# A change to a kernel

A Trainium2 kernel in raw Bass. Each change is traced through the code before it is run; then its result is given, and at the end why.

## The inputs

From the reference program:

~~~python
D_MODEL = 1024
BATCH = 1
SEQ = 512
DEPTH = 1
D_MIX = 2 * D_MODEL
D_POOL = D_MIX // 2
D_MLSTM = D_MIX - D_POOL
POOL_WINDOWS = (2, 4, 8, 16)
N_POOL_GROUPS = len(POOL_WINDOWS)
POOL_GROUP_DIM = D_POOL // N_POOL_GROUPS
N_HEADS = 4
HEAD_DIM = D_MLSTM // N_HEADS
QKV_BLOCK = 4
N_QKV_BLOCKS = D_MLSTM // QKV_BLOCK
CONV_WIDTH = 5
CHUNK = 128
N_DIRS = 2
EPS = 1e-6
NEG_INF = -1e30
DEPTH_2 = 2
N_MIXERS = 2
HEAD_DIM_2 = 64
ROPE_THETA = 10000.0
NORM_EPS = 1e-6
NSA_HEADS = 16
NSA_KV_HEADS = 4
CMP_LEN = 32
CMP_STRIDE = 16
CMP_HIDDEN = 256
SLC_LEN = 64
SLC_TOPK = 16
WIN_LEN = 512
FORCE_BONUS = 1e4
SLC_Q_CHUNK = 16
NSA_IN_DIM = NSA_HEADS * HEAD_DIM_2 + 6 * NSA_KV_HEADS * HEAD_DIM_2 + 3 * NSA_HEADS
SWA_HEADS = 16
SWA_KV_HEADS = 2
SWA_WINDOW = 128
SWA_IN_DIM = SWA_HEADS * HEAD_DIM_2 + 2 * SWA_KV_HEADS * HEAD_DIM_2
Q_BLOCK = 128
D_FF = 2816
CONV_WIDTH_2 = 3
N_A = (DEPTH_2 + 1) // 2
N_B = DEPTH_2 // 2
_drawn_inputs = setup_inputs
def setup_inputs(seed=0):
    out = dict(first_inputs(seed))
    for name, value in second_inputs(seed + 1).items():
        if name != "x":
            out[name + "_2"] = value
    return out
def setup_inputs(seed=0):
    import zlib
    import numpy as np
    out = dict(_drawn_inputs(seed))
    spreads = {}
    factors = {'conv_b': 3.187,
     'nsa_cmp_pe_2': 6.799,
     'nsa_gate_b_2': 3.787,
     'swa_b_qkv_2': 2.982,
     'swa_sinks_2': 59.28,
     'swa_b_o_2': 23.921,
     'ffn_conv_b_2': 3.977,
     'norm_mix_2': 6.056,
     'norm_ffn_2': 2.712,
     'norm_final_2': 7.768}
    for name, (base, spread) in spreads.items():
        noise = np.random.default_rng([zlib.crc32(name.encode()), seed]).standard_normal(out[name].shape)
        drawn = base * np.exp(spread * noise) if base else spread * noise
        out[name] = __import__('jax').numpy.asarray(drawn.astype(out[name].dtype))
    for name, factor in factors.items():
        out[name] = (out[name] * factor).astype(out[name].dtype)
    return out
~~~

## The kernel

This version passes the check below. Parts that the changes do not touch are left out, as marked.

~~~python
from contextlib import ExitStack
import numpy as np
import concourse.bass as bass
from concourse import mybir
F32 = mybir.dt.float32
F32R = mybir.dt.float32r
BF16 = mybir.dt.bfloat16
ALU = mybir.AluOpType
ACT = mybir.ActivationFunctionType
AX = mybir.AxisListType
P = 128
S = 512
# ... lines 13 to 17 left out
HD = 256
# ... lines 19 to 23 left out
DH = 64
# ... lines 25 to 36 left out
W0, T0, _w, _t = {}, {}, 0, 0
for _name, _n in STAGES:
    W0[_name], T0[_name] = _w, _t
# ... lines 40 to 45 left out
IN_AT = {t: p for p, t in enumerate(IN_ORDER)}
# ... lines 47 to 65 left out
def last_in_bank(bank, stage, n):
    return max((T0[stage] + j for j in range(n) if BANK[T0[stage] + j] == bank), default=-1)
XST = [("in", 8), ("wo_pool", 8), ("wo_m", 8), ("nsa", 8), ("gu0", 8), ("down0", FT),
       ("swa", 8), ("gu1", 8), ("down1", FT)]
X0, _x = {}, 0
for _name, _n in XST:
    X0[_name] = _x
    _x += _n
COLS, _c = {}, 0
for _name, _n in [("g_in", 8), ("g_out", 8), ("pool_scale", 8), ("conv_w", 40), ("conv_b", 8), ("mh", 8),
                  ("skip", 8), ("b_gates", 1), ("g_mix0", 8), ("g_mix1", 8), ("g_ffn0", 8), ("g_ffn1", 8),
                  ("g_fin", 8), ("b_q", 8), ("b_k", 1), ("b_v", 1), ("b_o", 8), ("fcw0", 3 * FT), ("fcw1", 3 * FT),
                  ("fcb0", FT), ("fcb1", FT), ("pe_k", 32), ("pe_v", 32)]:
    COLS[_name] = _c
    _c += _n
NCOL = _c
NROW = 64
LOW_PARTS = [7, 8, 9, 10]
MERGED = {"nsa_o": 3 * KT, "swa_o": NT * KT + 3 * KT}
MERGED_PARTS = {"nsa_o": (6, 7), "swa_o": (0, 6)}
# ... lines 86 to 93 stand in the diff
    return range(max(i - 1, 0), i + 1) if swa else range(i + 1)
OUT_DVE = 6
class Steps:
    def __init__(self, eng, sem):
        self.eng, self.sem, self.n, self.off = eng, sem, 0, 0
    def mark(self, ins):
        ins.then_inc(self.sem, 1)
        self.n += 1
        return self.n
    def wait(self, n=None):
        self.eng.wait_ge(self.sem, self.off + (self.n if n is None else n))
def build(nc, a):
    with ExitStack() as ctx:
        def sb(name, shape, dt=F32):
            return ctx.enter_context(nc.sbuf_tensor("sb_" + name, shape, dt))
        def sem(name):
            return ctx.enter_context(nc.semaphore(name))
        R = sb("resid", [P, KT, S])
        XH = sb("x_hi", [P, KT, S], F32R)
# ... lines 113 to 118 left out
        ident = sb("ident", [P, P])
# ... lines 120 to 125 left out
        PS = ctx.enter_context(nc.psum_tensor("ps", [P, 8, S], F32))
# ... lines 127 to 130 left out
        def carve(at, *shape):
            n = int(np.prod(shape))
            v = arena[:, at:at + n]
# ... lines 134 to 144 left out
        H = carve(o_u, NT, 1024)
# ... lines 146 to 161 left out
        ACOL = carve(o_nm + S, 8, DH)
# ... lines 163 to 177 left out
        VS, VW = carve(o + 10240, NT, NG, DH), carve(o + 11264, NT, NG, DH)
# ... lines 179 to 183 left out
        PE_ = carve(o1 + 8192, 2, 2, S)
        PT_ = carve(o1 + 10240, 2, 2, S)
        o2 = o1 + 12288
        WB = carve(o1 + 5120, 2, 2, P)
        CW2 = carve(o2, 2, 2, P)
        WN = carve(o2, 2, 2, P)
# ... lines 190 to 192 left out
        BDV = carve(o2 + 1792, 2, 4, DH)
# ... lines 194 to 206 left out
        four = lambda at: small[:, at:at + 16].rearrange("p (v h r) -> p v h r", h=2, r=2)
# ... lines 208 to 231 left out
        freed = sem("freed")
# ... lines 233 to 246 left out
        pooled_ready, sz_ready, pool_mm, yp_ready = sem("pooled_ready"), sem("sz_ready"), sem("pool_mm"), sem("yp_ready")
        k_mm, k_out, vt_mm, vt_out, gate_mm, g16 = (sem(x) for x in ("k_mm", "k_out", "vt_mm", "vt_out", "gate_mm", "g16"))
        qk_mm, qk_out, bdt_ready = sem("qk_mm"), sem("qk_out"), sem("bdt_ready")
        g_placed, f_rest, nm_ready, fm_ready, emt_ready, cols_mm, acol_ready = (
            sem(x) for x in ("g_placed", "f_rest", "nm_ready", "fm_ready", "emt_ready", "cols_mm", "acol_ready"))
        a_ready, yg_ready = sem("a_ready"), sem("yg_ready")
        m_bc, s_mm1, wd_ready, w_exp, p_ready, num_mm, den_ready, fwd_out, bwd_out = (
            sem(x) for x in ("m_bc", "s_mm1", "wd_ready", "w_exp", "p_ready", "num_mm", "den_ready", "fwd_out",
                             "bwd_out"))
        var_ready, hstd, inv_ready, xhat, xhat_last, yt_mm, skip_ready, yc_ready, ym_ready = (
            sem(x) for x in ("var_ready", "hstd", "inv_ready", "xhat", "xhat_last", "yt_mm", "skip_ready", "yc_ready",
                             "ym_ready"))
        kv_ready = sem("kv_ready")
        tok_t, tok_out = sem("tok_t"), sem("tok_out")
        gt_raw, gt_ready = sem("gt_raw"), sem("gt_ready")
        xv_ready = sem("xv_ready")
        xb_ready, hid_mm, hid_ready, cmp_mm, cmp_ready = (
            sem(x) for x in ("xb_ready", "hid_mm", "hid_ready", "cmp_mm", "cmp_ready"))
        cs_mm, cs_arg, cs_exp, cs_norm, cs_t, cs_tout, cs_o, cs_out = (
            sem(x) for x in ("cs_mm", "cs_arg", "cs_exp", "cs_norm", "cs_t", "cs_tout", "cs_o", "cs_out"))
        s_mm, nmax, p_exp, pt_mm, pt_d, pt_a, w_ready, w_copied, o_mm, o_done, merged = (
            sem(x) for x in ("s_mm", "nmax", "p_exp", "pt_mm", "pt_d", "pt_a", "w_ready", "w_copied",
                             "o_mm", "o_done", "merged"))
        o_step = sem("o_step")
        qb_ready, q_scaled = sem("qb_ready"), sem("q_scaled")
        sink_ready = sem("sink_ready")
        q_last = sem("q_last")
        ff_conv, ff_silu, mid_ready, down_mm = sem("ff_conv"), sem("ff_silu"), sem("mid_ready"), sem("down_mm")
        out_done = sem("out_done")
        rstd_spread, rstd_copied, sq_pairs = sem("rstd_spread"), sem("rstd_copied"), sem("sq_pairs")
        block = ctx.enter_context(nc.Block())
        def psum(bank, n=S):
            return PS[:, bank, 0:n]
        def xst(name):
            return X0[name]
        @block.sync
        def _(sp):
            def constants():
                for dst, name in ((wqkv, "wqkv"), (bdm, "bdm"), (poolw, "pool_w"),
                                  (invc, "invc"), (wg, "wg"), (ident[:], "ident"), (rows[:], "rows"),
                                  (masks32, "masks"), (cmask32, "cmask"),
                                  *[(place_w[32 * q:32 * q + 16], "place") for q in range(4)]):
                    sp.dma_start(dst, a[name]).then_inc(consts_in, 16)
            sp.dma_start(R[:, 0, :], a["x"][:, 0, :]).then_inc(x_in[0], 16)
            sp.dma_start(raw[:, 0], a["w"][stored(0)]).then_inc(raw_in[0], 16)
            for k in (2, 4, 6, 7):
# ... lines 293 to 310 left out
        def _(pool):
# ... lines 312 to 314 left out
            step = Steps(pool, o_step)
            def attention_out(stage, units, v0, swa):
# ... lines 317 to 319 left out
                n, groups = (1 if swa else 2), len(units) // (1 if swa else 2)
                for u in range(groups):
                    c, pairs, m, i = units[n * u]
                    t = TO[u % 2][0][:, 0:pairs]
                    at = slice(P * i, P * (i + 1))
                    pool.wait_ge(o_done, v0 + n * u + 1)
                    if not swa:
                        step.mark(nc.gpsimd.tensor_tensor(t, t, CO[:, c:c + pairs, at], ALU.add))
                        pool.wait_ge(o_done, v0 + 2 * u + 2)
                        step.wait()
                        step.mark(nc.gpsimd.tensor_tensor(t, t, TO[u % 2][1][:, 0:pairs], ALU.add))
                        step.wait()
                    for r in range(pairs):
                        step.mark(nc.gpsimd.tensor_copy(XH[:, c + r, at], t[:, r]))
                        step.wait()
                        nc.gpsimd.tensor_tensor(XL[:, c + r, at], t[:, r], XH[:, c + r, at].bitcast(F32), ALU.subtract
                                                ).then_inc(merged, 1)
                    if swa and u in LOW_PARTS:
                        part = LOW_PARTS.index(u)
                        w, ks = W0[stage] + 1, slice(2 * part, 2 * part + 2)
# ... lines 340 to 345 left out
            def gated(js):
                for j in js:
# ... lines 348 to 350 left out
            for w in range(1, NW):
# ... lines 352 to 369 left out
                if w == GATES:
                    nc.gpsimd.tensor_tensor(WH[:, w % SPL, :, DH:DH + 3 * HQ], raw[:, w % RAW, :, 0:3 * HQ],
# ... lines 372 to 381 left out
            for n, k in enumerate(range(OUT_DVE, KT)):
# ... lines 383 to 385 left out
        def _(act):
# ... lines 387 to 391 left out
            nc.scalar.copy(warm, eps)
            def high(w):
# ... lines 394 to 398 left out
                nc.scalar.copy(WH[:, w % SPL], raw[:, w % RAW]).then_inc(hi_made, 1)
# ... lines 400 to 407 left out
            def times_gain(ready, gain, behind=None, order=range(KT)):
                for n, k in enumerate(order):
                    if behind and k < KT - 1:
                        act.wait_ge(x_free, x_left(behind, k))
# ... lines 412 to 418 left out
            for k in range(KT):
                act.wait_ge(x_in[k], 16)
                nc.scalar.mul(XH[:, k], R[:, k], col("g_in", k)).then_inc(xh_ready, 1)
                if k == 0:
                    act.wait_ge(raw_in[0], 16)
                    nc.scalar.copy(WH[:, 0, KT // 2:], raw[:, 0, KT // 2:]).then_inc(w0_rest, 1)
# ... lines 425 to 433 left out
            for j in range(1, 32):
                if j >= 3:
                    high(j + 2)
                if j in (11, 13):
                    n = (j - 11) // 2
                    act.wait_ge(qk_mm, n + 1)
                    nc.scalar.copy(QK[:, 4 * n:4 * n + 4].rearrange("p k a b -> p (k a b)"), psum(7)).then_inc(qk_out, 1)
# ... lines 441 to 451 left out
            for k in range(KT):
                act.wait_ge(yp_ready, k + 1)
                nc.scalar.copy(XH[:, k], SZ[:, k]).then_inc(xh_ready, 1)
            for j in range(KT):
                act.wait_ge(xl_ready, X0["wo_pool"] + j + 1)
                act.wait_ge(k_mm, j + 1)
                nc.scalar.copy(K1[:, j], psum(2 + j % 2)).then_inc(k_out, 1)
# ... lines 459 to 463 left out
            step.mark(nc.scalar.activation(t[64:128], PS[64:128, 6, :], ACT.Abs))
# ... lines 465 to 474 left out
            def forward_out(h, i):
                n = NT * h + i
                act.wait_ge(den_ready, n + 1)
                nc.scalar.activation(H[:, i, HD * h:HD * (h + 1)], PS[:, 2 * (i % 3), 0:HD], ACT.Copy, scale=dn[:, 2:3]
# ... lines 479 to 483 left out
            def decay(h, j):
                act.wait_ge(wd_ready, 2 * (h + 1))
                for d in range(2):
# ... lines 487 to 493 left out
                    if others[1] > others[0]:
                        nc.scalar.activation(w[:, rest:rest + others[1] - others[0]],
                                             PS[:, 6 + d, others[0]:others[1]], ACT.Exp, bias=bias)
# ... lines 497 to 501 left out
            for h in range(HEADS - 1):
# ... lines 503 to 506 left out
                if h == HEADS - 2:
# ... lines 508 to 510 left out
                    for n in range(12):
                        hh = H[:, n % NT, HD * (n // NT):HD * (n // NT + 1)]
                        nc.scalar.activation(hh, hh, ACT.Identity, scale=rv[:, n:n + 1], bias=mb[:, n:n + 1]).then_inc(xhat, 1)
# ... lines 514 to 521 left out
            def gated_high(k):
# ... lines 523 to 527 left out
                nc.scalar.copy(XH[:, k], MZ[:, k]).then_inc(xh_ready, 1)
# ... lines 529 to 536 left out
            def two_squares(k):
                act.wait_ge(freed, T0["wo_m"] + k + 1)
# ... lines 539 to 547 left out
            times_gain(lambda k: (freed, T0["wo_m"] + k + 1), "g_mix0", "wo_m", range(KT - 1))
            two_squares(KT - 2)
            times_gain(lambda k: (freed, T0["wo_m"] + KT), "g_mix0", None, [KT - 1])
# ... lines 551 to 561 left out
            def compressed_tokens(tokens):
                for n in tokens:
                    for hh in range(2):
                        half, to = slice(DH * hh, DH * hh + DH), slice(DH * (n % 2), DH * (n % 2) + DH)
                        tok = VC[half].rearrange("p j (c x) -> p j x c", x=CLEN // 2)
                        out = XB[1][to, n // 2].rearrange("p (j h) c -> p h j c", h=2)
                        nc.scalar.activation(out[:, hh, :, 0:CMP], tok[:, :, n % 16, n // 16:n // 16 + CMP], ACT.Identity,
                                             bias=cols[half, COLS["pe_v"] + n:COLS["pe_v"] + n + 1]).then_inc(xv_ready, 1)
            def hidden(kv, n):
                act.wait_ge(hid_mm, n)
                nc.scalar.activation(HID[kv], PS[:, 2 + kv, 0:2 * P].rearrange("p (a b c) -> p a b c", a=2, b=NG),
                                     ACT.Gelu_apprx_tanh).then_inc(hid_ready, 1)
            for j in range(4, 16):
                high(W0["nsa"] + j + 2)
                if j == 4:
                    act.wait_ge(freed, T0["nsa"] + 2)
# ... lines 578 to 586 left out
            def c_tout(i):
# ... lines 588 to 590 left out
                nc.scalar.copy(PTC[i % 2], psum(6).rearrange("p (g t) -> p g t", g=NG)).then_inc(cs_tout, 1)
            def c_out(i, halves=range(2)):
                for gp in halves:
                    act.wait_ge(cs_o, 2 * i + gp + 1)
                    nc.scalar.copy(CO[:, 4 * gp:4 * gp + 4, P * i:P * (i + 1)], psum(4 + gp).rearrange("p (c t) -> p c t", t=P)
                                   ).then_inc(cs_out, 1)
            def values_out(n):
                act.wait_ge(tok_t, n + 2)
                g = 2 * (n % 2)
                nc.scalar.copy((VS, VW)[n // 2][:, :, g:g + 2, 0:DH], psum(7).rearrange("p (t g d) -> p t g d", t=NT, d=DH)
# ... lines 601 to 623 left out
            def attention(units, v0, swa, last_query=None):
                def exps(v):
                    c, pairs, m, i = units[v - v0]
                    n = score_columns(i, swa)
                    if v >= 2:
                        act.wait_ge(pt_mm, 2 * (v - 1))
                    for hh in range(2):
                        act.wait_ge(nmax, 2 * v + hh + 1)
                        for r in range(pairs):
                            ins = nc.scalar.activation(PE_[:, v % 2, hh, n * r:n * (r + 1)],
                                                       PS[:, 2 + 2 * (v % 2) + hh, n * r:n * (r + 1)], ACT.Exp,
                                                       bias=nmr[:, v % 4, hh, r:r + 1],
                                                       accum_out=sums[:, v % 4, hh, r:r + 1])
                        ins.then_inc(p_exp, 1)
                def evac(v):
                    c, pairs, m, i = units[v - v0]
                    n = P * pairs * len(key_tiles(i, swa))
                    act.wait_ge(pt_mm, 2 * v + 2)
                    if v >= 2:
                        act.wait_ge(o_mm, v - 1)
                    nc.scalar.copy(PT_[:, v % 2, 1, 0:n], psum(7, n)).then_inc(pt_a, 1)
                def copy_weight(v):
                    c, pairs, m, i = units[v - v0]
# ... lines 647 to 654 stand in the diff
                exps(v0)
                if not swa:
                    evac(v0)
                for v in range(v0, last):
                    if v + 1 < last:
                        exps(v + 1)
                    if last_query and v == v0:
                        last_query(0)
                    if swa or v > v0:
                        evac(v)
                    if v > v0:
                        copy_weight(v - 1)
                    if last_query and v == v0 + 1:
                        last_query(1)
                copy_weight(last - 1)
            def residual_squares(stage, q):
                done = lambda k: (freed, T0[stage] + k + 1)
                for k in range(KT - 1):
                    high(W0[stage] + k + 2)
# ... lines 674 to 676 left out
            def ffn(layer, q):
# ... lines 678 to 686 left out
                def hidden_high(f):
                    act.wait_ge(mid_ready, layer * FT + f + 1)
                    nc.scalar.copy(XH[:, f % 4], MID[:, f]).then_inc(xh_ready, 1)
# ... lines 690 to 711 left out
            times_gain(lambda k: (freed, T0["nsa_o"] + k + 1), "g_ffn0", "nsa_o")
# ... lines 713 to 725 left out
            def add_bias(j):
                if j in (0, 9):
                    act.wait_ge(freed, T0["swa"] + j + 1)
                    b, bias = TB[:, j // 9], col("b_v") if j == 0 else col("b_q", 7)
                else:
                    act.wait_ge(q_scaled, j)
                    b, bias = psum(BANK[T0["swa"] + j]), col("b_k") if j == 1 else col("b_q", j - 2)
# ... lines 733 to 740 left out
            values = psum(7).rearrange("p (t g d) -> p t g d", t=NT, d=DH)
            nc.scalar.copy(VS[:, :, 0:2, 0:DH], values).then_inc(tok_out, 1)
            act.wait_ge(sink_ready, 1)
            nc.scalar.activation(VW[:, :, 0:2, 0:DH], values, ACT.Copy, scale=but_first).then_inc(tok_out, 1)
# ... lines 745 to 755 left out
            times_gain(lambda k: (freed, T0["swa_o"] + k + 1), "g_ffn1", "swa_o")
            ffn(1, 5)
            for n, k in enumerate(LEFT):
# ... lines 759 to 765 left out
            nc.scalar.activation(tok_std, PS[:, 4:8, 0], ACT.Sqrt, scale=1.0 / D, bias=eps).then_inc(std_ready, 1)
# ... lines 767 to 770 left out
            nc.scalar.copy(rstd[:], psum(3)).then_inc(rstd_copied, 1)
# ... lines 772 to 775 left out
        def _(dve):
            step = Steps(dve, dve_step)
            def split_rest(x, gain, order=range(KT), at=0):
                for n, k in enumerate(order):
                    dve.wait_ge(xh_ready, X0[x] + at + n + 1)
# ... lines 781 to 787 left out
            def add_two_squares(k):
                for n, total in enumerate((RMS, rstd[:])):
# ... lines 790 to 796 left out
            def product(stage, j):
                dve.wait_ge(tile_used, W0[stage] + j + 1)
                return BANK[T0[stage] + j]
# ... lines 800 to 802 left out
            def add_residual(stage, bias=None, tiles=range(KT), behind=None):
                for k in tiles:
# ... lines 805 to 810 left out
                    if behind and k >= 1:
                        behind(k - 1)
# ... lines 813 to 815 left out
            halves = (slice(0, KT // 2), slice(KT // 2, KT))
# ... lines 817 to 831 left out
            def set_up(j):
# ... lines 833 to 843 left out
                if j == 4:
                    for dst, src in ((identb[:], ident[:]), (masks[:], masks32), (cmask[:], cmask32)):
# ... lines 846 to 864 left out
            def pool_tile(p, j):
# ... lines 866 to 874 left out
                while sh < w:
# ... lines 876 to 878 left out
                    src, dst, sh = dst, (s1 if dst is s0 else s0), 2 * sh
# ... lines 880 to 891 left out
            for p, t in enumerate(IN_ORDER[:3 * KT]):
# ... lines 893 to 919 left out
            step.mark(nc.vector.scalar_tensor_tensor(lf[64:128], PS[64:128, 6, :], 0.0, t[64:128], ALU.min, ALU.subtract))
# ... lines 921 to 924 left out
            nc.vector.tensor_tensor(A[0:64], PS[0:64, 6, :], F[0:64], ALU.subtract).then_inc(a_ready, 1)
# ... lines 926 to 941 left out
            def products(h, js):
                if h >= 1:
                    dve.wait_ge(num_mm, 8 * h)
                for j in js:
                    dve.wait_ge(s_mm1, NT * h + j + 1)
                    for d in range(2):
# ... lines 948 to 950 left out
                        nc.vector.scalar_tensor_tensor(PW[d][:, offs[d][j]:offs[d][j] + hi_ - lo_], PS[:, 2 + j, lo_:hi_],
# ... lines 952 to 958 left out
            def head_out(h):
                for i in range(NT):
                    b = 2 * (i % 3)
                    den = PS[:, b:b + 2, 256]
# ... lines 963 to 974 left out
                    nc.vector.scalar_tensor_tensor(out, PS[:, b + 1, 0:HD], dn[:, 3:4], out, ALU.mult, ALU.add
# ... lines 976 to 1014 left out
            for n in range(12, 16):
                hh = H[:, n % NT, HD * (n // NT):HD * (n // NT + 1)]
                nc.vector.tensor_scalar(hh, hh, mv[:, n, 0:1], rv[:, n:n + 1], ALU.subtract, ALU.mult).then_inc(xhat_last, 1)
# ... lines 1018 to 1041 left out
            add_residual("wo_m", tiles=range(KT - 1), behind=behind_wo_m)
# ... lines 1043 to 1062 left out
            def compressed_tokens(groups):
                pe0 = COLS["pe_k"]
                for g in groups:
                    half = slice(DH * (g % 2), DH * (g % 2) + DH)
                    tok = KC[half, g // 2].rearrange("p (c x two) -> p two x c", two=2, x=8)
                    pe = cols[half, pe0:pe0 + CLEN].rearrange("p (m two) -> p two m", two=2)
                    for par in range(2):
                        for mh in range(2):
                            ins = nc.vector.tensor_tensor(
                                XB[0][DH * par:DH * par + DH, 8 * mh:8 * mh + 8, g, 0:CMP],
                                tok[:, par, :, mh:mh + CMP],
                                pe[:, par, 8 * mh:8 * mh + 8].unsqueeze(2).broadcast_to([DH, 8, CMP]), ALU.add)
                            ins.then_inc(xb_ready, 1)
            t0 = T0["nsa"]
# ... lines 1077 to 1086 left out
            for n, out in enumerate((KS[:, 0], KS[:, 1], KW[:, 0], KW[:, 1])):
# ... lines 1088 to 1091 left out
            def compressed_keys():
                dve.wait_ge(cmp_mm, 1)
                for odd in range(2):
                    q = slice(DH * odd, DH * odd + DH)
                    nc.vector.tensor_copy(BDK[q, :, CP * odd:CP * odd + CP],
                                          PS[q, 2, 2 * P:3 * P].rearrange("p (g o c) -> p g o c", g=2, o=2)[:, :, odd]
                                          ).then_inc(cmp_ready, 1)
            def compressed_values():
                dve.wait_ge(cmp_mm, 2)
                for r in range(4):
                    q = slice(32 * r, 32 * r + 32)
                    nc.vector.tensor_copy(BDV[q, :, r, :], PS[q, 4, 0:2 * P].rearrange("p (g d) -> p g d", g=2)[:, :, 0:DH]
                                          ).then_inc(cmp_ready, 1)
            for n in range(8):
                rotary(psum(product("nsa", 8 + n)), csr, snr, QN[:, n], float(DH) ** -0.5, t0 + 9 + n)
# ... lines 1107 to 1111 left out
            def c_arg(i):
                s_ = PS[:, 2:4, :].rearrange("p a (r c) -> p a r c", c=P)[:, :, :, 0:2 * CP]
# ... lines 1114 to 1159 left out
            halves = psum(7).rearrange("p (t o x) -> p t o x", o=2, x=DH)[:, :, :, 0:48]
# ... lines 1161 to 1170 left out
            c_arg(3)
            c_norm(2)
            c_norm(3)
            tokens(4)
            def last_chunk():
                for gp in range(2):
                    dve.wait_ge(cs_o, 2 * NT - 1 + gp)
                    nc.vector.tensor_copy(CO[:, 4 * gp:4 * gp + 4, P * (NT - 1):S], psum(4 + gp).rearrange("p (c t) -> p c t", t=P)
                                          ).then_inc(cs_out, 1)
            def attention(units, v0, swa, queries=None):
                def maxima(v):
                    c, pairs, m, i = units[v - v0]
                    n = pairs * score_columns(i, swa)
                    dve.wait_ge(s_mm, v + 1)
                    b = 2 + 2 * (v % 2)
                    s_ = PS[:, b:b + 2, 0:n].rearrange("p h (r n) -> p h r n", r=pairs)
                    low = nmr[:, v % 4, :, 0:pairs]
                    for hh in range(2):
                        nc.vector.tensor_reduce(low[:, hh], s_[:, hh], AX.X, ALU.max, negate=True).then_inc(nmax, 1)
# ... lines 1190 to 1196 stand in the diff
                def weight(v):
                    c, pairs, m, i = units[v - v0]
                    dve.wait_ge(p_exp, 2 * v + 2)
                    total, inv = sums[:, v % 4, :, 0:pairs], tot[:, :, 0:pairs]
                    out = WN[:, v % 2, 0:pairs].rearrange("p r (h d) -> p h r d", d=DH)
                    spread = lambda x: x.unsqueeze(3).broadcast_to([P, 2, pairs, DH])
                    if v >= 2:
                        dve.wait_ge(o_mm, v - 1)
                    if swa:
                        step.mark(nc.vector.reciprocal(inv, total))
                        step.wait()
                        nc.vector.tensor_copy(out, spread(inv)).then_inc(w_ready, 1)
                    else:
                        g = GT[:, i].rearrange("p (g r x) -> p g r x", g=NG, x=3)
                        g = g[:, 2 * (c // 4):2 * (c // 4) + 2, c % 4:c % 4 + pairs, 1 + m]
                        step.mark(nc.vector.reciprocal(inv, total))
                        step.wait()
                        nc.vector.tensor_tensor(out, spread(inv), spread(g), ALU.mult).then_inc(w_ready, 1)
                    dve.wait_ge(w_ready, v + 1)
                def output(v):
                    c, pairs, m, i = units[v - v0]
                    dve.wait_ge(o_mm, v + 1)
                    u = (v - v0) // (1 if swa else 2)
                    if u >= 2:
                        dve.wait_ge(merged, chunks[u - 2])
                    dve.wait_ge(w_copied, v + 1)
                    nc.vector.tensor_tensor(TO[u % 2][m][:, 0:pairs], PS[:, v % 2, 0:P * pairs].rearrange("p (r q) -> p r q", q=P),
                                            WB[:, v % 2, 0:pairs], ALU.mult).then_inc(o_done, 1)
                chunks, done = [], NT * KT if swa else 0
                for c, pairs, m, i in units:
                    if m == (0 if swa else 1):
                        done += pairs
                        chunks.append(done)
                last = v0 + len(units)
# ... lines 1231 to 1242 left out
                for v in range(v0, last):
                    if v + 2 < last:
                        maxima(v + 2)
                    if v + 1 < last:
                        evac(v + 1)
                        weight(v + 1)
                    if v > v0:
                        output(v - 1)
                    if queries and 1 <= v - v0 <= 4:
                        queries(1 + v - v0)
                output(last - 1)
            def sinks():
# ... lines 1255 to 1257 left out
                step.mark(nc.vector.tensor_scalar(but_first, ident[:, 0:1], -1.0, 1.0, ALU.mult, ALU.add))
                for n, rest in enumerate((rest0, rest1, None)):
                    step.mark(nc.vector.tensor_copy(sink_parts[:, n], left))
                    step.wait()
                    if rest is not None:
# ... lines 1263 to 1265 left out
                for n in range(3):
                    row = slice(32 * n, 32 * n + 1)
# ... lines 1268 to 1273 left out
            def ffn(layer):
                st, t0 = f"gu{layer}", T0[f"gu{layer}"]
# ... lines 1276 to 1311 left out
                for n, k in enumerate(LEFT):
# ... lines 1313 to 1322 left out
            add_residual("nsa_o", tiles=range(KT - 1), behind=lambda k: k and add_square(3, k))
# ... lines 1324 to 1335 left out
            t0 = T0["swa"]
# ... lines 1337 to 1343 left out
            def turned(j):
                dve.wait_ge(qb_ready, j + 1)
                rotary(psum(BANK[t0 + j]), cs, sn, KS[:, 0] if j == 1 else QN[:, j - 2],
                       1.0 if j == 1 else float(DH) ** -0.5, t0 + j + 1)
            def queries(n):
                if n == 0:
                    turned(8)
                if n == 1:
                    scaled(9)
                if n == 2:
                    dve.wait_ge(qb_ready, 10)
                    step.mark(nc.vector.scalar_tensor_tensor(TS, TB[:, 1], -(float(DH) ** -0.5), sn, ALU.mult, ALU.mult))
                if n == 3:
                    step.wait()
                    step.mark(nc.vector.scalar_tensor_tensor(TB[:, 1], TB[:, 1], float(DH) ** -0.5, cs, ALU.mult, ALU.mult))
# ... lines 1359 to 1365 left out
            for j in range(2, 9):
                scaled(j)
                turned(j - 1)
            attention(SWA_UNITS, len(NSA_UNITS), True, queries)
            add_residual("swa_o", "b_o", tiles=range(KT - 1), behind=lambda k: k and add_square(5, k))
# ... lines 1371 to 1388 left out
        def _(pe):
# ... lines 1390 to 1402 left out
            def channel_major(stage, j, n):
                w, t = W0[stage] + j, T0[stage] + j
# ... lines 1405 to 1408 left out
                if j == 0 and stage != "in" and stage not in MERGED:
                    for n_, k in enumerate(order):
# ... lines 1411 to 1413 left out
                    for n_, k in enumerate(order):
# ... lines 1415 to 1418 left out
                if w == GATES:
                    for x in (XH, XL):
                        for k in range(KT):
                            ins = mm(psum(BANK[t]), WH[:, s, k], x[:, k], start=(x is XH and k == 0), stop=(x is XL and k == KT - 1))
                    ins.then_inc(tile_used, 1)
                    return
                if (stage, j) in LOW_LAST:
                    for x in (XH, XL):
                        for k in range(KT):
                            mm(psum(BANK[t]), WH[:, s, k], x[:, k], start=(x is XH and k == 0), stop=False)
# ... lines 1429 to 1494 left out
            def merged_part(stage, j, ks):
                w, t = W0[stage] + j, T0[stage] + j
# ... lines 1497 to 1506 left out
            def linear(stage, n=KT, q=None, first=0):
                for j in range(first, n):
# ... lines 1509 to 1512 left out
                    if j == {"in": 3, "swa": 2}.get(stage, 1) and q is not None:
# ... lines 1514 to 1520 left out
            def first_two(stage):
                w, t = W0[stage], T0[stage]
                s0, s1 = w % SPL, (w + 1) % SPL
                order = list(enumerate(LEFT if stage == "swa" else range(KT)))
# ... lines 1525 to 1547 left out
            def hidden_product(kv):
                pe.wait_ge(*((xv_ready, 64) if kv else (xb_ready, 16)))
                pe.wait_ge(consts_in, 16 * 18)
                for ht in range(2):
                    for m in range(16):
                        ins = mm(PS[:, 2 + kv, P * ht:P * (ht + 1)], CW1[kv][:, m, P * ht:P * (ht + 1)],
                                 XB[kv][:, m].rearrange("p g c -> p (g c)"), start=(m == 0), stop=(m == 15))
                ins.then_inc(hid_mm, 1)
            def compressed_values():
                pe.wait_ge(kv_ready, 1)
                pe.wait_ge(freed, T0["nsa"] + 15)
                for gp in range(2):
                    for ht in range(2):
                        ins = mm(PS[:, 4, P * gp:P * (gp + 1)], HIDR[:, 2 * ht + gp].rearrange("p r c -> p (r c)"),
                                 CW2[:, 1, ht], start=(ht == 0), stop=(ht == 1))
                ins.then_inc(cmp_mm, 1)
            def turn_values(n, src, ready, value, bank_free):
# ... lines 1565 to 1567 left out
                for i in range(NT):
                    ins = nc.tensor.transpose(PS[:, 7, P * i:P * (i + 1)], src[:, P * i:P * (i + 1)], ident[:])
                ins.then_inc(tok_t, 1)
            def head_scores(h, js=range(NT)):
                for j in js:
# ... lines 1573 to 1578 left out
            def merge_maps(n):
# ... lines 1580 to 1582 left out
                for j in range(4 * n, 4 * n + 4):
                    ins = mm(PS[:, 7, P * (j % 4):P * (j % 4) + P], BDT[1][:, j], BDT[0][:, j], start=True, stop=True)
# ... lines 1585 to 1600 left out
            for j in range(KT):
# ... lines 1602 to 1609 left out
                for i in range(NT):
                    ins = mm(PS[:, 5, P * i:P * (i + 1)], U[:, j, UPAD + P * i:UPAD + P * (i + 1)],
                             BD[2][:, j].rearrange("p a b -> p (a b)"), start=True, stop=True)
                ins.then_inc(vt_mm, 1)
                if j % 2 == 1:
                    for q in range(4):
                        n = j - 1 + q // 2
                        ins = mm(PS[32 * q:32 * q + 32, 7, :], wgm[:, 16 * (q % 2) + n], U[:, n, UPAD:UPAD + S] if q % 2 else C[:, n],
# ... lines 1618 to 1629 left out
            def maxima_rows(h):
# ... lines 1631 to 1637 left out
                for d in range(2):
                    q = slice(32 * d, 32 * d + 32)
                    mm(psum(6 + d), ident[q, 32 * d + h:32 * d + h + 1].broadcast_to([32, P]), NM[q], start=True, stop=True
                       ).then_inc(m_bc, 1)
            def numerator(h, i, d):
                js = range(i + 1) if d == 0 else range(i, NT)
                for j in js:
                    at = offs[d][j] + (P * (i - j) if d == 0 else P * i)
                    ins = mm(PS[:, 2 * (i % 3) + d, 0:257], PW[d][:, at:at + P], V1[:, j, h], start=(j == js[0]), stop=(j == js[-1]))
                return ins
            def numerators(h):
# ... lines 1649 to 1652 left out
                if early:
                    pe.wait_ge(freed, T0["wo_pool"] + 6)
# ... lines 1655 to 1658 left out
                for i in range(NT):
# ... lines 1660 to 1665 left out
                    for d in range(2):
                        if i == 0:
                            pe.wait_ge(freed, T0["wo_pool"] + (3 + d if h == 0 else min(4 + h, 6)))
                        numerator(h, i, d).then_inc(num_mm, 1)
            def turn_head(j):
# ... lines 1671 to 1679 left out
                for i in range(NT):
                    ins = nc.tensor.transpose(PS[:, TURNED[j], P * i:P * (i + 1)], H[:, i, P * j:P * (j + 1)], ident[:])
# ... lines 1682 to 1684 left out
            pe.wait_ge(freed, T0["wo_pool"] + 2)
            for n, src in ((0, gr[3]), (1, gr[5])):
                for i in range(NT):
                    ins = nc.tensor.transpose(PS[:, 1, 64 * (4 * n + i):64 * (4 * n + i) + 64], src[0:64, P * i:P * (i + 1)],
                                              ident[0:64, 0:64])
# ... lines 1690 to 1718 left out
            for ht in range(2):
                ins = mm(PS[:, 2, 2 * P:3 * P], CW2[:, 0, ht], HID[0][:, ht].rearrange("p g c -> p (g c)"), start=(ht == 0), stop=(ht == 1))
# ... lines 1721 to 1723 left out
            def c_scores(i):
                if i == 0:
                    pe.wait_ge(freed, T0["nsa"] + 16)
# ... lines 1727 to 1729 left out
                for gp in range(2):
                    mm(psum(2 + gp).rearrange("p (r c) -> p r c", c=P), identb[:],
                       cmask[:, i].unsqueeze(1).broadcast_to([P, 4, P]), start=True, stop=False)
                    for r in range(4):
                        ins = mm(PS[:, 2 + gp, P * r:P * (r + 1)], QN[:, 4 * gp + r, P * i:P * (i + 1)], BDK[:, gp],
                                 start=False, stop=(r == 3))
                ins.then_inc(cs_mm, 1)
            def c_turn(i):
# ... lines 1738 to 1740 left out
                for n in range(4):
                    ins = nc.tensor.transpose(PS[:, 6, P * n:P * (n + 1)],
                                              SX[i % 2][:, 4 * n:4 * n + 4].rearrange("p r c -> p (r c)"), ident[:])
                ins.then_inc(cs_t, 1)
            def c_out(i):
                pe.wait_ge(cs_tout, i + 1)
                pe.wait_ge(cmp_ready, 6)
                for c in range(KT):
# ... lines 1749 to 1751 left out
                    ins = mm(PS[:, 4 + gp, P * r:P * (r + 1)], BDV[:, gp, 2 * (c % 2):2 * (c % 2) + 2].rearrange("p r d -> p (r d)"),
# ... lines 1753 to 1755 left out
            def last_tile_part(ks):
                w, t = W0["nsa"] + 20, T0["nsa"] + 20
# ... lines 1758 to 1766 left out
            t0 = T0["nsa"]
# ... lines 1768 to 1788 left out
            def last_chunk():
# ... lines 1790 to 1792 left out
                pe.wait_ge(freed, T0["nsa_o"])
            def attention(stage, units, v0, swa, lead=None, last_tile=None):
                def score(v):
                    c, pairs, m, i = units[v - v0]
                    js = key_tiles(i, swa)
                    n, k0 = score_columns(i, swa), P * js[0]
                    K = KS[:, 0] if swa else (KS, KW)[m][:, c // 4]
                    if v - v0 >= 2 or v >= 2 and not swa:
                        pe.wait_ge(p_exp, 2 * (v - 1))
                    if swa:
                        pe.wait_ge(*((q_last, 1) if c == 6 else (freed, T0["swa"] + 2 + c + pairs)))
                        pe.wait_ge(sink_ready, 1)
                    if swa and v == v0 + 1:
                        pe.wait_ge(freed, T0["swa"] + 7)
                    s_ = [PS[:, 2 + 2 * (v % 2) + hh, 0:n * pairs].rearrange("p (r n) -> p r n", r=pairs) for hh in range(2)]
                    to = 1 if swa else 0
                    k1 = k0 + P * len(js)
                    for r in range(pairs):
                        for hh in range(2):
                            half = slice(DH * hh, DH * hh + DH)
                            mm(s_[hh][:, r, to:n], QN[half, c + r, P * i:P * (i + 1)], K[half, k1 - n + to:k1], start=(r == 0), stop=False)
                    masked = lambda x, at=0: masks[:, x, at:].unsqueeze(1).broadcast_to([P, pairs, P - at])
                    for hh in range(2):
                        if swa:
                            mm(s_[hh][:, :, 0], oneb[:, 0:1].broadcast_to([P, P]), sink_rows[:, 8 * hh + c:8 * hh + c + pairs],
                               start=False, stop=False)
                        if swa and i >= 1:
                            mm(s_[hh][:, :, 1:P], identb[:], masked(2, 1), start=False, stop=False)
                        ins = mm(s_[hh][:, :, n - P:n], identb[:], masked(1), start=False, stop=True)
# ... lines 1822 to 1835 stand in the diff
                    pe.wait_ge(pt_d, v + 1)
                    pe.wait_ge(pt_a, v + 1)
                    if v >= 2:
# ... lines 1839 to 1852 stand in the diff
                score(v0)
                if lead:
                    lead()
                    turn(v0)
                    pe.wait_ge(cs_out, 2 * NT)
                score(v0 + 1)
                if last_tile:
                    last_tile()
                    pe.wait_ge(freed, T0["swa"] + 8)
                    pe.wait_ge(tok_out, 6)
                    turn(v0)
                for v in range(v0, last):
                    if v + 2 < last:
                        score(v + 2)
                    if v + 2 == last and not swa:
                        pe.wait_ge(p_exp, 2 * (last - 1))
                        merged_part(stage, 0, range(MERGED_PARTS[stage][0]))
                    if v == v0 and not swa:
                        output(v)
# ... lines 1872 to 1878 stand in the diff
                merged_part(stage, 0, range(early, most))
                merged_part(stage, 1, range(3))
                merged_part(stage, 0, range(most, KT))
                merged_part(stage, 1, range(3, KT))
            def ffn(layer, q):
                st, sd = f"gu{layer}", f"down{layer}"
                w0, t0, x0 = W0[st], T0[st], X0[st]
                wd, xd = W0[sd], X0[sd]
                linear(st, 2 * FT, q)
                order = sorted(range(KT), key=lambda k: last_in_bank(k, st, 2 * FT))
                for f in range(FT):
                    s, x = (wd + f) % SPL, f % 4
                    pe.wait_ge(tile_split, wd + f)
                    pe.wait_ge(xh_ready, xd + f + 1)
                    if f == 0:
                        for k in order:
                            if last_in_bank(k, st, 2 * FT) >= 0:
                                pe.wait_ge(freed, last_in_bank(k, st, 2 * FT) + 1)
                            mm(psum(k), WH[:, s, k], XH[:, x], start=True, stop=False)
                            mm(psum(k), WL[:, s, k], XH[:, x], start=False, stop=False)
                        pe.wait_ge(xl_ready, xd + 1)
# ... lines 1900 to 1904 left out
                    for n, k in enumerate(LEFT if f == FT - 1 else range(KT)):
# ... lines 1906 to 1913 left out
            pe.wait_ge(o_done, len(NSA_UNITS))
            linear("nsa_o", first=2)
# ... lines 1916 to 1919 left out
            linear("swa", 9, 4, first=2)
            attention("swa_o", SWA_UNITS, len(NSA_UNITS), True, None, lambda: channel_major("swa", 9, 10))
            pe.wait_ge(o_done, len(NSA_UNITS) + len(SWA_UNITS))
            linear("swa_o", first=2)
            ffn(1, 5)
            pe.wait_ge(down_added, KT + 4)
            for n, squares in enumerate((SQ6[0], SQ6[2], RMS)):
                pe.wait_ge(*((sq_pairs, n + 1) if n < 2 else (sq_acc, 7 * 6 + 3)))
                for i in range(NT):
                    ins = mm(PS[:, 4 + i, 0:1], squares[:, P * i:P * (i + 1)], ones[:, 0:1], start=(n == 0), stop=(n == 2))
# ... lines 1930 to 1932 left out
            for bank in (2, 3):
                for i in range(NT):
                    ins = nc.tensor.transpose(PS[:, bank, P * i:P * (i + 1)], tok_rstd[:, i:i + 1].broadcast_to([P, P]), ident[:])
# ... lines 1936 to 1943 left out
def _constants():
# ... lines 1945 to 1957 left out
    inv = np.float32(10000.0) ** (-np.arange(0, DH, 2, dtype=np.float32) / np.float32(DH))
# ... lines 1959 to 1966 left out
    return {
        "ident": np.eye(P, dtype=np.float32),
# ... lines 1969 to 1973 left out
def _layout(i):
# ... lines 1975 to 1977 left out
    head_nsa = [(2 * (c // 4) + hh) * 4 + c % 4 for c in range(8) for hh in range(2)]
    head_swa = [hh * 8 + c for c in range(8) for hh in range(2)]
    rot = lambda heads: np.concatenate([h * DH + PERM for h in heads])
    flat = lambda heads: np.concatenate([h * DH + np.arange(DH) for h in heads])
    nw = f["nsa_w_in_2"][0]
    kv = lambda n: nw[:, HQ * DH + 256 * n:HQ * DH + 256 * (n + 1)]
    gates = np.zeros((D, P), np.float32)
    gates[:, 0:48] = nw[:, HQ * DH + 6 * 256:]
    k4, k2 = rot(range(4)), rot(range(2))
    nsa = np.concatenate([kv(1), kv(0)[:, k4], kv(2)[:, k4], kv(4)[:, k4], nw[:, :HQ * DH][:, rot(head_nsa)],
                          gates, kv(3), kv(5)], 1)
    sw, sbias = f["swa_w_qkv_2"][0], f["swa_b_qkv_2"][0]
    swa = np.concatenate([sw[:, HQ * DH:HQ * DH + P][:, k2], sw[:, :HQ * DH][:, rot(head_swa)], sw[:, HQ * DH + P:]], 1)
# ... lines 1991 to 2003 left out
    for name, v in (("g_in", f["norm_in_g"][0]), ("g_out", f["norm_out_g"]), ("pool_scale", f["pool_scale"][0]),
# ... lines 2005 to 2007 left out
                    ("b_q", sbias[:HQ * DH][rot(head_swa)]), ("b_k", sbias[HQ * DH:HQ * DH + P][k2]),
                    ("b_v", sbias[HQ * DH + P:]),
# ... lines 2010 to 2018 left out
    w1 = [w1[0].reshape(CLEN, DH, 256)[:, PERM].reshape(16, P, 256), w1[1].reshape(16, P, 256)]
# ... lines 2020 to 2042 left out
~~~

## The check

Each version is built for the chip and then run in the instruction-level simulator with its race detector on. The run must end, and the outputs must be finite and agree with the reference within bounds. A version can fail by a data race, a semaphore race, a deadlock, NaN or inf, wrong values, a read of memory that it has not written, or a refusal by the build. The simulator fills memory that was never written with NaN and refuses most reads of bytes that still belong to an earlier tile.

## Change 1, to the kernel above

~~~diff
--- before.py
+++ after.py
@@ -86,8 +86,9 @@
 TURNED = [6, 7, 4, 5, 0, 1, 6, 7]
 NSA_UNITS = [(c, 1 if i >= 2 else 2, m, i) for i in range(NT) for c in range(0, 8, 1 if i >= 2 else 2) for m in range(2)]
 SWA_UNITS = [(c, 2, 0, i) for cs_, is_ in (((0, 2, 4), (1, 2, 0)), ((6,), (0, 1, 2)), ((0, 2, 4, 6), (3,))) for i in is_ for c in cs_]
-def maxima_done(v):
-    return 2 * v + 2
+HALVES = (slice(0, P // 2), slice(P // 2, P))
+def weight_columns(v):
+    return 2 * P + P * (v % 2)
 def score_columns(i, swa):
     return P * len(key_tiles(i, swa)) + (1 if swa and i == 0 else 0)
 def key_tiles(i, swa):
@@ -647,8 +648,9 @@
                     act.wait_ge(o_mm, v + 1)
                     if v >= 2:
                         act.wait_ge(o_done, v - 1)
-                    nc.scalar.copy(WB[:, v % 2, 0:pairs], PS[:, v % 2, 2 * P:2 * P + P * pairs].rearrange("p (r q) -> p r q", q=P)
-                                   ).then_inc(w_copied, 1)
+                    to = weight_columns(v)
+                    nc.scalar.copy(WB[:, v % 2, 0:pairs].rearrange("p r (h q) -> p r h q", h=2),
+                                   PS[:, 0:2, to:to + DH * pairs].rearrange("p h (r q) -> p r h q", q=DH)).then_inc(w_copied, 1)
                 last = v0 + len(units)
                 if not swa:
                     values_out(3)
@@ -1190,7 +1192,7 @@
                 def evac(v):
                     c, pairs, m, i = units[v - v0]
                     n = P * pairs * len(key_tiles(i, swa))
-                    dve.wait_ge(pt_mm, 2 * v + 1)
+                    dve.wait_ge(pt_mm, 2 * v + 2)
                     if v >= 2:
                         dve.wait_ge(o_mm, v - 1)
                     nc.vector.tensor_copy(PT_[:, v % 2, 0, 0:n], psum(6, n)).then_inc(pt_d, 1)
@@ -1822,14 +1824,17 @@
                     ins.then_inc(s_mm, 1)
                 def turn(v):
                     c, pairs, m, i = units[v - v0]
+                    js, n = key_tiles(i, swa), score_columns(i, swa)
+                    blocks = pairs * len(js)
                     for hh in range(2):
                         pe.wait_ge(p_exp, 2 * v + hh + 1)
-                        if v >= 1:
-                            pe.wait_ge(pt_a if hh else pt_d, v)
-                        js, n = key_tiles(i, swa), score_columns(i, swa)
-                        for b in range(pairs * len(js)):
-                            at = n * (b // len(js) + 1) - P * (len(js) - b % len(js))
-                            ins = nc.tensor.transpose(PS[:, 6 + hh, P * b:P * (b + 1)], PE_[:, v % 2, hh, at:at + P], ident[:])
+                        if v >= 1 and hh == 0:
+                            pe.wait_ge(pt_d, v)
+                            pe.wait_ge(pt_a, v)
+                        for b in range(blocks):
+                            at, to = n * (b // len(js) + 1) - P * (len(js) - b % len(js)), DH * (blocks * hh + b)
+                            for q, rows_ in enumerate(HALVES):
+                                ins = nc.tensor.transpose(PS[:, 6 + q, to:to + DH], PE_[rows_, v % 2, hh, at:at + P], ident[rows_, rows_])
                         ins.then_inc(pt_mm, 1)
                 def output(v):
                     c, pairs, m, i = units[v - v0]
@@ -1839,14 +1844,18 @@
                         pe.wait_ge(o_done, v - 1)
                     pe.wait_ge(w_ready, v + 1)
                     for r in range(pairs):
-                        nc.tensor.transpose(PS[:, v % 2, P * (2 + r):P * (3 + r)], WN[:, v % 2, r], ident[:])
+                        to = weight_columns(v) + DH * r
+                        for q, rows_ in enumerate(HALVES):
+                            nc.tensor.transpose(PS[:, q, to:to + DH], WN[rows_, v % 2, r], ident[rows_, rows_])
                     js = key_tiles(i, swa)
+                    blocks = pairs * len(js)
                     for n, j in enumerate(js):
                         V = VW if (j < i if swa else m) else VS
                         for hh in range(2):
                             g = hh if swa else 2 * (c // 4) + hh
-                            pt = PT_[:, v % 2, hh, 0:P * pairs * len(js)].rearrange("p (r j q) -> p j r q", r=pairs, q=P)
-                            ins = mm(PS[DH * hh:DH * hh + DH, v % 2, 0:P * pairs].rearrange("p (r q) -> p r q", q=P), V[:, j, g],
+                            pt = PT_[:, v % 2, :, DH * blocks * hh:DH * blocks * (hh + 1)].rearrange(
+                                "p h (r j q) -> p j r h q", r=pairs, q=DH)
+                            ins = mm(PS[DH * hh:DH * hh + DH, v % 2, 0:P * pairs].rearrange("p (r h q) -> p r h q", h=2, q=DH), V[:, j, g],
                                      pt[:, n], start=(n == 0), stop=(n == len(js) - 1))
                     ins.then_inc(o_mm, 1)
                 last = v0 + len(units)
@@ -1872,7 +1881,7 @@
                     if v + 1 < last:
                         turn(v + 1)
                     if last_tile and v < v0 + 2:
-                        pe.wait_ge(freed, T0["swa"] + 9 + v - v0)
+                        pe.wait_ge(freed, T0["swa"] + 10)
                     if v > v0 or swa:
                         output(v)
                 early, most = MERGED_PARTS[stage]
~~~

### Trace

1. Hunks in order.
   - Module level: `maxima_done` goes. `HALVES` and `weight_columns(v)` = 256 + 128·(v%2) arrive.
   - ACT `copy_weight`: reads `PS[:, 0:2, to:to + DH * pairs]`, banks 0 and 1, into `WB[:, v % 2]`; the source was bank v%2.
   - DVE `evac`: waits `pt_mm` 2v+2 instead of 2v+1. Reads bank 6.
   - PE `turn`: 64-row transposes, row half q into bank 6+q. The waits on `pt_d` and `pt_a` move to hh == 0.
   - PE `output`: weight transposes, half q into bank q, and a regrouped `pt` moving operand.
   - PE loop: the SWA wait on `freed` becomes T0["swa"]+10 for both first trips.

2. Names and values of `turn`. No printed line uses `maxima_done`. A transpose of `PE_[rows_, v % 2, hh, at:at + P]` ([64,128]) with `ident[rows_, rows_]` ([64,64]) gives [128,64], the shape of `PS[:, 6 + q, to:to + DH]`. For pairs = 2 and one key tile, blocks = 2: hh = 0 fills columns 0 and 64, hh = 1 fills 128 and 192. That is 256 columns per bank, and `evac` copies n = 128·2·1 = 256. For SWA with i >= 1, blocks = 4 and the bank is filled to 512. For NSA i = 3, pairs = 1, blocks = 4: 512 again. All copied columns are written.

3. Is `pt` indexed consistently? `PT_[:, v % 2, :, DH * blocks * hh:...]` has the bank half as h, then (r j q). Block b is r·len(js)+j, as `turn` computes with `b // len(js)` and `b % len(js)`. The output view is "p (r h q)", so query 64h+q lands at its former column. `WB` viewed as "p r (h q)" takes the weight in the same order. Values agree.

4. Row tiles. The Trainium skill says different row tiles may not write one PSUM bank at once. Half 0 always targets bank 6 (or 0) and half 1 bank 7 (or 1), so the concurrent halves use separate banks. The later product uses all 128 rows. This closes by the 6 + q and q indices.

5. Banks 6 and 7 across engines. Both engines now wait for 2v+2 increments of `pt_mm`, so neither reads while hh = 1 still writes both banks. `turn(v)` waits `pt_d` >= v and `pt_a` >= v before its first transpose. Could `evac` then wait for ever? DVE's evac(v+1) needs turn(v+1), which PE issues before output(v); turn(v+1) needs only the evacs of v. No cycle.

6. SWA start: v0 = 48, since NSA has 16 units for i = 0, 1 and 32 for i = 2, 3. PE now waits for tile 9 to be freed before output(48). `last_tile()` issues tile 9 before `turn(v0)`. `queries(2..5)` come from the DVE loop, so `queries(1)`, with `scaled(9)`, must be issued in left-out lines 1231 to 1242, apparently before the loop. DVE's output(48) comes only in trip v0+1. On the printed lines no cycle shows; the exact `freed` increment is left out.

7. Banks 0 and 1. Weight bytes for even v are columns 256–383 of both banks and for odd v 384–511. Products use columns 0–255 of bank v%2. Reuse of unit v-2's weight columns: PE waits `o_done` >= v-1, DVE's `output(v-2)` having waited `w_copied` >= v-1. Byte overlap is closed.

8. Is that enough per bank? Before, unit v touched only bank v%2, and the `o_done` v-1 wait covered the last user, v-2. Now output(v) writes both banks, and bank (v-1)%2 belongs to unit v-1. Take v = 10. PE waits: `pt_d` >= 11, `pt_a` >= 11, `o_done` >= 9 (unit 8), `w_ready` >= 11. It then transposes into banks 0 and 1 and accumulates in bank 0.
   - ACT in trip 10: `exps(11)`, `evac(10)`, `copy_weight(9)`. evac(10) gives `pt_a` 11. That releases PE's output(10), while copy_weight(9), needing only `o_mm` >= 10 and `o_done` >= 8, is ACT's next instruction. It reads banks 0 and 1, columns 384–511.
   - PE is writing columns 256–383 of banks 0 and 1, and 0–127 of bank 0, at that time. No wait of PE covers `w_copied` 10.

9. Does another edge order them indirectly? PE runs `turn(11)` before output(10); it needs `p_exp` of unit 11, from exps(11), which precedes copy_weight(9) on ACT. Score(12) needs `p_exp` 22, earlier still. In the other direction, copy_weight(9) waits nothing that PE signals after output(10) begins. Unordered both ways.

10. DVE likewise. Trip 10 does `maxima(12)`, `evac(11)`, `weight(11)`, `output(9)`. output(9) reads bank 1, columns 0–127, after `o_mm` 10 and `w_copied` 10. PE's output(10) needs `w_ready` 11, from weight(10) in trip 9, so its half-1 transposes into bank 1 are unordered with that read. Before the change they went to bank 0.

11. Do disjoint columns excuse this? The Trainium skill's PSUM page says any two engines on one bank and 32-partition quadrant at once raise `PSUM_COLLISION`, disjoint columns included, and that guarding must be by bank × quadrant. The operands of the transposes and of both readers span the quadrants: transposes write 128 partitions, and both readers read 128. So column separation by `weight_columns` does not close it.

12. Accumulation bits: transposes of unit v into bank 1 - v%2 meet no open group, since unit v-1's last product has stop set and precedes in PE order. No wrong sum from that.

13. Weighing. Shapes, values, byte reuse and waits on banks 6 and 7 close. What remains is PE writing both of banks 0 and 1 in output(v) while ACT's copy_weight(v-1) reads both and DVE's output(v-1) reads one, with no wait between. It recurs on almost every unit, and the ACT pair is released by the same `pt_a` increment. The forecast is a PSUM bank conflict. The doubt left is whether the detector judges by bytes alone, in which case the column split would carry it.

Verdict before the run: it fails with a data race (chance of passing: 27 in 100).

### Result

The version failed with a data race.

~~~text
PsumBankConflict: PSUM bank conflict (core 0): PE WRITE(ps) and the earlier Activation READ(ps) both use PSUM bank 0, partitions 0-31, and nothing orders them: the earlier instruction is Activation instruction #380 and engine PE is only synchronized with Activation instructions through #379.
Prior Instruction I-2126 : ACT TensorCopy wait:S[o_mm]>=1 out=[dt.float32@sb_arena_set+19008:[[30712, 128], [1, 256]]] in=[dt.float32@ps_set+256:[[4096, 128], [64, 2], [512, 2], [1, 64]]]  update:S[w_copied]++1
Current Instruction I-9423 :  PE Matmult wait:S[w_ready]>=2 out=[dt.float32@ps_set+384:[[4096, 128], [1, 64]]] in=[dt.float32@sb_ident_set:[[128, 64], [1, 64]], dt.float32@sb_arena_set+26432:[[30712, 64], [1, 128]]] start_tensor_calc=True stop_tensor_calc=True is_transpose=True tile_size=(64, 128) tile_position=(0, 0) 
~~~

## Trying a fix

Steps 8 and 10 found it. Here v = 1: PE's `w_ready` 2 transpose at offset 384 enters bank 0 while ACT's `o_mm` 1 copy, offset 256, still reads unit 0's weights. PE must wait `o_done` v from v = 1; DVE's `output(v-1)` waits `w_copied` v first, covering both readers.

~~~diff
--- before.py
+++ after.py
@@ -1841,6 +1841,6 @@
                     pe.wait_ge(pt_d, v + 1)
                     pe.wait_ge(pt_a, v + 1)
-                    if v >= 2:
-                        pe.wait_ge(o_done, v - 1)
+                    if v >= 1:
+                        pe.wait_ge(o_done, v)
                     pe.wait_ge(w_ready, v + 1)
                     for r in range(pairs):
~~~

The wait puts both readers of unit v-1 before unit v's transposes, and so also orders DVE's `output(v-1)` before ACT's `copy_weight(v)`. The risk is a deadlock: DVE runs `evac(v+1)` and `weight(v+1)` before `output(v-1)`. They need `turn(v+1)`, which PE issues before `output(v)`, so no cycle shows. Left-out bank assignments at the attention boundaries leave some doubt, but a pass is likely. Chance of passing: 84 in 100.

The patched version passed the check.

The run confirms that the wait removes the reported conflict and leaves no fault in the simulator; the patched version was not run on a chip. It cures the fault, keeps the whole change, and gives up overlap of `output(v)` on PE with the previous unit's readers. No run tested the DVE pair alone. In the forecast, "They need `turn(v+1)`" is false of `weight(v+1)`, which waits on `p_exp` and, from unit 2, `o_mm`.

## Why change 1 failed

The deciding rule is that no two engines may use one PSUM bank and 32-partition quadrant with nothing ordering them. It is in the message and on the Trainium skill's PSUM page. That page makes an actual overlap harmful on a chip (`PSUM_COLLISION`, wrong reads) even at disjoint columns; this was not run on a chip.

Before the change, unit v used only bank `v % 2` here, so neighbouring units never met, and `o_done` >= v-1 covered unit v-2.

The trace in hindsight. Step 8 decided it, with step 11; the reported pair is the same at v = 1.
Step 5 is false at v = 0: "turn(v+1), which PE issues before output(v)". For NSA the first trip runs `output(0)` and then `turn(1)`. Its "turn(v+1) needs only the evacs of v" is false too: `turn` also waits on `p_exp`, as step 9 says.
Step 8, "0–127 of bank 0", is false: unit 10 has i = 1 and pairs = 2, so the product spans 0–255. Step 10, "reads bank 1, columns 0–127", is false likewise: unit 9 also has 2 pairs, so 0–255.
Step 6 rested on left-out lines for `queries(1)` and the `freed` increment.
The result settles step 13's doubt: the detector judges by bank. The DVE pair of step 10 was not the one reported; the patched version orders it with the same `o_done` wait.
Step 13's "What remains" is incomplete. Nothing in the changed code ordered ACT's `copy_weight(v)`, which reads both banks after `o_done` >= v-1, with DVE's `output(v-1)`, which reads bank `(v-1) % 2`. The trace missed this read-read pair, and the patch orders it through PE's `output(v)` and `o_mm`.

To carry over. When a change spreads a unit's PSUM scratch from its own parity bank over both banks, recheck the accesses of neighbouring units on PE, ACT and DVE by bank and quadrant, two readers on different engines included; disjoint columns do not replace an ordering.
